# Two-layer trunk with attention, convolution and squared-ReLU MLP branches, final norm

A Trainium2 kernel in Tile, and a series of changes to it. Each change is traced through the code, then its result is given.

The kernel runs two layers over 256 tokens of width 1024 and ends with a norm over each token. Weights arrive in chunks of 1024 columns as `raw`, are split into a high part `whi` and a remainder `wlo`, and feed the tensor engine, which accumulates the products in PSUM banks. Engine calls are first recorded as ops; `Plan.place` then orders them by dependencies, slots, keys and estimated costs and issues them in that order. Tiles get their slots by tag when they are first placed, and the framework derives the semaphores between engines from the accesses. The last half of the final projection is done in three parts, so that the norm's sums of squares can follow each part and the stores each token block.

## The inputs

The reference program's inputs, by name, type and shape:

~~~text
x: float32 [1, 256, 1024]
positions: int32 [1, 256]
rel_bias: float32 [32, 8]
g_final: float32 [1024]
g_mix: float32 [2, 1024]
w_in: float32 [2, 1024, 5280]
swa_sinks: float32 [2, 8]
g_q_norm: float32 [2, 256]
w_q_up: float32 [2, 256, 768]
g_kv_norm: float32 [2, 128]
w_kv_up: float32 [2, 128, 1024]
w_dw: float32 [2, 31, 1, 512]
b_dw: float32 [2, 512]
g_conv_ln: float32 [2, 512]
b_conv_ln: float32 [2, 512]
w_branch: float32 [2, 3, 512, 1024]
w_out: float32 [2, 1024, 1024]
g_mlp: float32 [2, 1024]
w_up: float32 [2, 1024, 4096]
w_down: float32 [2, 4096, 1024]
~~~

## The kernel

This version passes the check below. Parts that the changes do not touch are left out, as marked.

~~~python
import heapq
from contextlib import ExitStack, contextmanager
import numpy as np
import concourse.bacc as bacc
import concourse.bass as bass
import concourse.tile as tile
from concourse import mybir
from concourse._compat import with_exitstack
F32 = mybir.dt.float32
F32R = mybir.dt.float32r
BF16 = mybir.dt.bfloat16
I32 = mybir.dt.int32
AF = mybir.ActivationFunctionType
ALU = mybir.AluOpType
AX = mybir.AxisListType
PSUM = bass.MemoryType.PSUM
P = 128
DEPTH, S, D, DFF = 2, 256, 1024, 4096
EPS = 1e-6
NEG = -1e30
QA, KA, UB, GB, CQ, CKV, GATE = 0, 512, 768, 1280, 1792, 2048, 2208
GMIX, GMLP, BDW, GLN, BLN, GQ, GKV, NVEC = 0, 8, 16, 20, 24, 28, 30, 31
C_ID, C_FOLD, C_MASK, C_BLK, C_FREQ, C_TURN, C_SIGN, C_MID, C_HALF, NCONST = (
    0, 128, 256, 512, 544, 545, 546, 547, 548, 549)
LAST = 4
START, WINDOW, WINDOW_COLUMNS = 0.55, 3.4133, 3150.0
SCALE_C = float(96 ** -0.5)
SLOTS = {
# ... lines 29 to 33 left out
SPLIT = {
# ... lines 35 to 37 left out
EVAC = {
# ... lines 39 to 41 left out
PLACE = {
# ... lines 43 to 45 left out
K = {"bias": 10, "dist": -4, "small": 5, "rope": -17}
# ... lines 47 to 50 left out
PATIENCE = {"PE": 0.0, "ACT": 0.001, "DVE": 0.006, "POOL": 0.0, "DMA": 0.0}
FLOOR = {"rope": 12.0, "dist": 20.0}
# ... lines 53 to 76 left out
class View:
    __slots__ = ("tile", "ap", "chain")
    def __init__(self, t, ap, chain=()):
        self.tile, self.ap, self.chain = t, ap, chain
    def _via(self, name, *args, **kw):
        return View(self.tile, getattr(self.ap, name)(*args, **kw), self.chain + ((name, args, kw),))
    def __getitem__(self, index):
        return self._via("__getitem__", index)
    def rearrange(self, pattern, **kw):
        return self._via("rearrange", pattern, **kw)
    def unsqueeze(self, axis):
        return self._via("unsqueeze", axis)
    def to_broadcast(self, shape):
        return self._via("to_broadcast", shape)
    def bitcast(self, dtype):
        return self._via("bitcast", dtype)
    @property
    def shape(self):
        return self.ap.shape
    @property
    def dtype(self):
        return self.ap.dtype
    def free_size(self):
        return self.ap.free_size()
    def box(self):
# ... lines 102 to 119 left out
    def real(self):
        a = self.tile.place()
        for name, args, kw in self.chain:
            a = getattr(a, name)(*args, **kw)
        return a
class VTile:
    def __init__(self, plan, shape, dtype, name, tag, pool, real=None):
        self.plan, self.shape, self.dtype, self.name, self.tag, self.pool, self.got = plan, shape, dtype, name, tag, pool, real
        self.row_bytes = int(np.prod(shape[1:])) * mybir.dt.size(dtype)
        self.psum = pool == "psum"
        self.log, self.left, self.held, self.seq = [], 0, real is not None, None
    def place(self):
        if self.got is None:
            bufs = SLOTS["sm"] if self.pool == "small" else SLOTS[self.tag]
            self.got = self.plan.pools[self.pool].tile(self.shape, self.dtype, name=self.name, tag=self.tag, bufs=bufs)
        return self.got
class Key:
    __slots__ = ("pos", "terms")
    def __init__(self, pos, **terms):
        self.pos, self.terms = float(pos), terms
    def __add__(self, n):
        return Key(self.pos + n, **self.terms)
    def value(self):
        return self.pos + sum(f * K[name] for name, f in self.terms.items())
# ... lines 144 to 146 left out
LATENCY = {
# ... lines 148 to 153 left out
class Plan:
    def __init__(self, tc, pools):
        self.tc, self.pools = tc, pools
        self.ops, self.key, self.joined, self.names, self.floor = [], Key(0), None, 0, 0.0
        self.shapes = bacc.Bacc("TRN2", target_bir_lowering=False, num_devices=1)
    def tile(self, shape, dtype, name, tag=None, pool="sbuf", real=None):
        self.names += 1
        t = VTile(self, shape, dtype, name, tag or name, pool, real)
        return View(t, self.shapes.dram_tensor(f"v{self.names}", shape, dtype, kind="Internal").ap())
    @contextmanager
    def at(self, key):
        old, self.key = self.key, key if isinstance(key, Key) else Key(key)
        yield
        self.key = old
    @contextmanager
    def not_before(self, us):
        self.floor = us
        yield
        self.floor = 0.0
    @contextmanager
    def together(self):
        self.joined = []
        yield
        self.joined = None
# ... lines 178 to 212 left out
    def place(self):
        for op in self.ops:
            op.rank = op.key.value()
            op.wait, op.ready = len(op.after), op.floor
            for o in op.after:
                o.next.append(op)
# ... lines 219 to 232 left out
        while True:
# ... lines 234 to 271 left out
            avail[op.engine].remove(op)
            order.append(op)
            op.first = t
            op.end = end
            for v in op.tiles:
                v.left -= 1
                if not v.left and v.got is None:
                    heapq.heappush(free[v.pool, v.tag], end + (2.0 if op.dma else 0.25 if v.psum else 0.15))
            for n in op.next:
                n.ready = max(n.ready, end + n.after[op])
                n.wait -= 1
                if not n.wait:
                    avail[n.engine].append(n)
        assert len(order) == len(self.ops), (len(order), len(self.ops))
        self.order, self.estimate = order, max(clock.values())
        with self.tc.manual_schedule():
            for op in order:
                for call in op.calls:
                    call()
class Engine:
    def __init__(self, plan, name, engine):
        self.plan, self.name, self.engine = plan, name, engine
    def __getattr__(self, op):
        fn = getattr(self.engine, op)
        def call(*args, **kw):
# ... lines 297 to 302 left out
            def issue():
                real = {k: v.real() if isinstance(v, View) else v for k, v in kw.items()}
                if op == "memset":
                    return fn(real["out"], real["value"])
                return fn(**real)
            self.plan.add(self.name, issue, getattr(self, "cost_" + self.name.lower())(op, kw), reads, writes,
                          self.columns(op, kw) if self.name == "PE" else 0.0)
        return call
    @staticmethod
    def columns(op, kw):
        w = kw["in_"] if op == "transpose" else kw["lhsT"]
        passes = 2 if op == "transpose" else 4 if w.dtype == F32 else 1
        return kw["out"].free_size() * (w.shape[0] / P) ** 2 * kw["out"].shape[0] / P * passes
    @staticmethod
    def cost_pe(op, kw):
        n = kw["out"].free_size()
        if op == "transpose":
            return 2 * n / 2400 + 0.002
        if kw["lhsT"].dtype == F32R:
            return max(n / 2400 + 0.0133, 0.112)
        passes = 4 if kw["lhsT"].dtype == F32 else 1
        if passes == 4 and n <= 2:
            return 0.21
        if kw["lhsT"].free_size() == 64:
            return 0.14 if passes == 4 else 0.08
        return passes * max(n, 55) / 2400 + 0.003
    @staticmethod
    def cost_dve(op, kw):
        src = kw.get("in_", kw.get("in0"))
        n = (src if op == "tensor_reduce" else kw["out"]).free_size()
        if op in ("tensor_copy", "tensor_scalar") and src.tile.psum is False:
            n /= 2 if mybir.dt.size(src.dtype) == 4 else 4
        pointers = sum(isinstance(kw.get(k), View) for k in ("scalar", "scalar1", "scalar2"))
        return n / 960 + 0.068 + 0.061 * pointers
    @staticmethod
    def cost_act(op, kw):
        n = kw["out"].free_size()
        pointers = sum(isinstance(kw.get(k), View) for k in ("scale", "bias", "accum_out"))
        if n == 1 and kw.get("func") in (AF.Sin, AF.Exp):
            return 1.38
        return n / 1200 + (0.052 if kw["in_"].tile.psum else 0.093) + 0.093 * pointers
    @staticmethod
    def cost_pool(op, kw):
        n = kw["out"].free_size()
        if kw.get("op") == ALU.pow:
            return 0.33 + 0.22 * n
        return 0.1 if op == "memset" else max(n * 2.1 / 960 + 0.1, 0.27)
    @staticmethod
    def cost_dma(op, kw):
        v = kw["out"] if isinstance(kw["out"], View) else kw["in_"]
        return max(v.free_size() * v.shape[0] * mybir.dt.size(v.dtype) / (290e3 if v.shape[0] == P else 230e3), 0.5)
@with_exitstack
def trunk(ctx: ExitStack, tc: tile.TileContext, A, out):
    nc = tc.nc
    const = ctx.enter_context(tc.tile_pool(name="const", bufs=1))
    pools = {
        "sbuf": ctx.enter_context(tc.tile_pool(name="sbuf", bufs=1)),
        "small": ctx.enter_context(tc.tile_pool(name="small", bufs=4)),
        "psum": ctx.enter_context(tc.tile_pool(name="psum", bufs=1, space=PSUM)),
    }
    scratch = ctx.enter_context(tc.tile_pool(name="scratch", bufs=1, space=bass.MemoryType.DRAM))
    plan = Plan(tc, pools)
    T, V, SC = Engine(plan, "PE", nc.tensor), Engine(plan, "DVE", nc.vector), Engine(plan, "ACT", nc.scalar)
    G, Q = Engine(plan, "POOL", nc.gpsimd), Engine(plan, "DMA", nc.sync)
    QA2 = Engine(plan, "DMA", nc.scalar)
    def keep(shape, dtype, name):
        return plan.tile(shape, dtype, name, real=const.tile(shape, dtype, name=name))
    def slab(dt, name, tag):
        return plan.tile([P, 4, 256], dt, name, tag)
    def two_parts():
        return plan.tile([P, 4, 2, S], F32R, "xp", "x")
    def row(name):
        return plan.tile([P, S], F32, name, "row")
    def tiny(n, name):
        return plan.tile([P, n], F32, name, pool="small")
    def bank(tag):
        return plan.tile([P, 512], F32, "bank_" + tag, tag, "psum")
    def bc(v, n, axis=1):
        a = v.unsqueeze(axis)
        shape = list(a.shape)
        shape[axis] = n
        return a.to_broadcast(shape)
    plan.key = Key(-50)
    cst = keep([P, NCONST], F32, "cst")
    x2 = keep([P, 2, D], F32, "x2")
    x = [x2[:, t, :] for t in range(2)]
    xin = A["x"].rearrange("o (t p) d -> p (o t) d", p=P)
    def load_x(c):
        (QA2 if c == 1 else Q).dma_start(out=x2[:, :, c * 256:(c + 1) * 256], in_=xin[:, :, c * 256:(c + 1) * 256])
    load_x(0)
    vec = keep([P, DEPTH * NVEC], F32, "vec")
    QA2.dma_start(out=vec, in_=A["vecs"])
    for c in range(1, 4):
        plan.key = Key(-20.5 + c)
        load_x(c)
    plan.key = Key(-18.5, small=1)
    posb = keep([P, S], I32, "posb")
    Q.dma_start(out=posb, in_=A["positions"].broadcast_to([P, S]))
    Q.dma_start(out=cst[:, P:], in_=A["consts"][:, P:])
    posc = keep([P, 2], I32, "posc")
    Q.dma_start(out=posc, in_=A["positions"].rearrange("o (t p) -> p (o t)", p=P))
    relb = keep([P, 8], F32, "relb")
    for k in range(4):
        Q.dma_start(out=relb[32 * k:32 * (k + 1)], in_=A["rel_bias"])
    wdw = keep([P, DEPTH, 4, 31], F32, "wdw")
    Q.dma_start(out=wdw, in_=A["w_dw"])
    sink = keep([P, DEPTH * 8], F32, "sink")
    Q.dma_start(out=sink, in_=A["swa_sinks"].rearrange("(o l) h -> o (l h)", o=1).broadcast_to([P, DEPTH * 8]))
    plan.key = Key(-45)
    ident = keep([P, P], F32, "ident")
    G.memset(ident, 0.0)
    G.affine_select(out=ident, in_=ident, compare_op=ALU.not_equal, fill=1.0, base=0, pattern=[[-1, P]], channel_multiplier=1)
    mask_pd = cst[:, C_MASK:C_MASK + 2 * P]
    identb = keep([P, P], BF16, "identb")
    maskb = keep([P, P], BF16, "maskb")
    ones = keep([P, 1], F32, "ones")
    mhalf = keep([P, 2], F32, "mhalf")
    warm = keep([P, 1], F32, "warm")
    warmb = keep([P, P], BF16, "warmb")
    V.memset(warmb, 0.0)
    def warm_up(n):
        bk = bank("mm")
        for _ in range(n):
            T.matmul(out=bk, lhsT=warmb, rhs=bc(warmb, 4), start=True, stop=True)
    warm_up(7)
    G.memset(warm, 0.0)
    SC.activation(warm, warm, AF.Sin)
    G.memset(mhalf, -0.5)
    G.memset(ones, 1.0)
    part = keep([P, P], F32, "part")
    G.memset(part, 1.0 / 512)
    plan.key = Key(-20)
    V.tensor_copy(out=identb, in_=ident)
    V.tensor_copy(out=maskb, in_=mask_pd[:, P:])
    nsink = keep([P, DEPTH * 8], F32, "nsink")
    G.tensor_scalar(out=nsink, in0=sink, scalar1=-1.0, scalar2=None, op0=ALU.mult)
    hvec = keep([P, DEPTH * NVEC], F32, "hvec")
    G.tensor_scalar(out=hvec, in0=vec, scalar1=0.5, scalar2=None, op0=ALU.mult)
    u = keep([P, 4, 30 + S], F32, "u")
    G.memset(u[:, :, 0:30], 0.0)
    turn = keep([P, S], F32, "turn")
    trig = keep([P, S], F32, "trig")
    biasT = keep([P, 8, 384], F32, "biasT")
    def pv(l, col):
        return vec[:, l * NVEC + col:l * NVEC + col + 1]
    def hv(l, col):
        return hvec[:, l * NVEC + col:l * NVEC + col + 1]
    def rope_table():
        work = slab(F32, "rope", "v")
        turns, ang, kh = work[:, 0, :], work[:, 1, :], work[:, 2, :]
        V.tensor_copy(out=ang, in_=posb)
        V.tensor_scalar(out=ang, in0=ang, scalar1=cst[:, C_FREQ:C_FREQ + 1], scalar2=None, op0=ALU.mult)
        V.tensor_scalar(out=turns, in0=ang, scalar1=1.0 / (2 * np.pi), scalar2=cst[:, C_TURN:C_TURN + 1],
                        op0=ALU.mult, op1=ALU.add)
        magic = 1.5 * 2.0 ** 23
# ... lines 458 to 479 left out
    def distances():
        n = plan.tile([P, 384], BF16, "dist_qk", "row")
        for kb in range(2):
            w = S - kb * P
            diff = plan.tile([P, w], I32, "diff", "row")
            G.tensor_tensor(out=diff, in0=posb[:, kb * P:], in1=posc[:, kb:kb + 1].to_broadcast([P, w]), op=ALU.subtract)
            V.tensor_scalar(out=n[:, 256 * kb:256 * kb + w], in0=diff, scalar1=0.0, scalar2=255.0, op0=ALU.max, op1=ALU.min)
        upper = plan.tile([P, P], BF16, "upper", "row")
# ... lines 488 to 491 left out
        far = plan.tile([P, S], BF16, "far", real=scratch.tile([P, S], BF16, name="far"))
# ... lines 493 to 506 left out
    def bias_table():
        rb = []
        rest = relb
        for i in range(3):
            piece = plan.tile([P, 8], BF16, f"rbp{i}", pool="small")
# ... lines 512 to 516 left out
            blk = plan.tile([P, 4, 8], BF16, f"rbb{i}", pool="small")
# ... lines 518 to 538 left out
    def plain(src, r0, rows, c0, cols):
        def load(dst):
            Q.dma_start(out=dst.rearrange("p (k c) -> p k c", c=cols),
                        in_=src[r0:r0 + rows, c0:c0 + cols].rearrange("(k p) c -> p k c", p=P))
        return load
    def two_columns(src, k, c0, c1):
        def load(dst):
            d = dst.rearrange("p (k j c) -> p k j c", k=2, j=2)
            w = src[k * 256:(k + 1) * 256, c0:2 * c1 - c0].rearrange("(k p) (j c) -> p k j c", p=P, j=2)[:, :, :, 0:256]
            for kk in range(2):
                Q.dma_start(out=d[:, kk], in_=w[:, kk])
        return load
    def swa_queries(src, k):
        def load(dst):
            d = dst.rearrange("p (k j h c) -> p k j h c", k=2, j=4, h=2)
            with plan.together():
                for h in range(2):
                    for kk in range(2):
                        Q.dma_start(out=d[:, kk, :, h, :], in_=src[(2 * k + kk) * P:(2 * k + kk + 1) * P, h * 256:(h + 1) * 256]
                                    .rearrange("p (j c) -> p j c", j=4))
        return load
    def low_rank_kv(src, k):
        def load(dst):
            d = dst.rearrange("p (k c) -> p k c", c=256)
            with plan.together():
                for o, c0, n in ((0, 0, 160), (160, 144, 16), (176, 128, 16)):
                    Q.dma_start(out=d[:, :, o:o + n],
                                in_=src[k * 512:(k + 1) * 512, CKV + c0:CKV + c0 + n].rearrange("(k p) c -> p k c", p=P))
        return load
    def query_up(src, k):
        def load(dst):
            d = dst.rearrange("p (h c) -> p h c", c=P)
            w = src[k * P:(k + 1) * P, :].rearrange("p (h c) -> p h c", c=96)
            with plan.together():
                for o, c0, n in ((0, 0, 96), (96, 80, 16), (112, 64, 16)):
                    Q.dma_start(out=d[:, :, o:o + n], in_=w[:, :, c0:c0 + n])
        return load
    def keys_values_up(src):
        def load(dst):
            with plan.together():
                for i in range(2):
                    Q.dma_start(out=dst[:, i * 512:(i + 1) * 512].rearrange("p (h c) -> p h c", c=64),
                                in_=src.rearrange("p (h c) -> p h c", c=P)[:, :, i * 64:(i + 1) * 64])
        return load
# ... lines 583 to 603 left out
    def begin(name, l):
        section[0] = f"{name}{l}"
    def chunk(rotary=False):
        i = used[0]
        used[0] += 1
        with plan.at(i - 20.0):
            raw = plan.tile([P, 1024], F32, "raw")
            loads[i](raw)
        with plan.at(Key(i, **{"split_" + section[0]: -1}) if i else Key(-12)):
            hi, lo = plan.tile([P, 1024], F32R, "whi"), plan.tile([P, 1024], F32R, "wlo")
            cuts = () if rotary else ((0, 512), (512, 1024)) if i == 0 else ((0, 1024),)
            for c0, c1 in cuts:
                a, b, c = (v[:, c0:c1] for v in (raw, hi, lo))
                SC.copy(out=b, in_=a)
                V.tensor_tensor(out=c, in0=a, in1=b, op=ALU.subtract)
            if rotary:
                a, b, c = (v.rearrange("p (k c) -> p k c", c=256) for v in (raw, hi, lo))
                SC.copy(out=b[:, :, 0:192], in_=a[:, :, 0:192])
                V.tensor_tensor(out=c[:, :, 0:P], in0=a[:, :, 0:P], in1=b[:, :, 0:P], op=ALU.subtract)
                V.tensor_tensor(out=b[:, :, 192:256], in0=a[:, :, P:192], in1=b[:, :, P:192], op=ALU.subtract)
        plan.key = Key(i)
        return hi, lo
    @contextmanager
    def evacuation():
        with plan.at(Key(used[0] - 1, **{"evac_" + section[0]: -1})):
            yield
    def halves(v):
        return v.rearrange("p (i s) -> p i s", s=S)
    def mm3(o, lh, ll, rh, rl, start, stop):
        with plan.together():
            T.matmul(out=o, lhsT=lh, rhs=rh, start=start, stop=False)
            T.matmul(out=o, lhsT=lh, rhs=rl, start=False, stop=False)
            T.matmul(out=o, lhsT=ll, rhs=rh, start=False, stop=stop)
    def split_out(src, hi, lo, scale=None):
        if scale is None:
            SC.copy(out=hi, in_=src)
            V.tensor_tensor(out=lo, in0=src, in1=hi, op=ALU.subtract)
        else:
            SC.activation(hi, src, AF.Copy, scale=scale)
            V.scalar_tensor_tensor(out=lo, in0=src, scalar=scale, in1=hi.bitcast(F32), op0=ALU.mult, op1=ALU.subtract)
    def feature_major(xh, xl):
        banks = [bank("mm"), bank("mm")]
        for k in range(4):
            hi, lo = chunk()
            for ct in range(4):
                o = banks[ct // 2][:, (ct % 2) * 256:(ct % 2 + 1) * 256]
                for kk in range(2):
                    kt = 2 * k + kk
                    cs = slice(kk * 512 + ct * P, kk * 512 + (ct + 1) * P)
                    mm3(o, hi[:, cs], lo[:, cs], xh[kt // 4][:, kt % 4, :], xl[kt // 4][:, kt % 4, :],
                        kt == 0 and ct % 2 == 0, kt == 7 and ct % 2 == 1)
        return banks
    def feature_pairs(xp):
        banks = [bank(t) for t in ("mm", "mm", "ps", "ps")]
        for k in range(4):
            hi, lo = chunk()
            cts = [(ct,) for ct in range(4)] if k == 3 else [range(4)]
            for some in cts:
                for short in (False, True):
                    for ct in some:
                        for kk in range(2):
                            kt = 2 * k + kk
                            cs = slice(kk * 512 + ct * P, kk * 512 + (ct + 1) * P)
                            both = xp[kt // 4][:, kt % 4, :, :]
                            if short:
                                T.matmul(out=banks[ct][:, 0:S], lhsT=lo[:, cs], rhs=both[:, 0, :], start=False, stop=kt == 7)
                            else:
                                T.matmul(out=banks[ct], lhsT=hi[:, cs], rhs=both.rearrange("p a s -> p (a s)"), start=kt == 0,
                                         stop=False)
        return banks
    def token_major(banks, nchunk, kt0, ah, al, first, last):
        for k in range(nchunk):
            hi, lo = chunk()
            for t in range(2):
                for kk in range(2):
                    kt = kt0 + 2 * k + kk
                    ts = slice(t * P, (t + 1) * P)
                    cs = slice(kk * 512, (kk + 1) * 512)
                    mm3(banks[t], ah[kt // 4][:, kt % 4, ts], al[kt // 4][:, kt % 4, ts], hi[:, cs], lo[:, cs],
                        first and k == 0 and kk == 0, last and k == nchunk - 1 and kk == 1)
    def squares(c, ss, *ts):
        for t in ts or range(2):
            junk = plan.tile([P, 512], BF16, "junk")
            SC.activation(junk, x[t][:, c * 512:(c + 1) * 512], AF.Square, accum_out=ss[:, 2 * t + c:2 * t + c + 1])
    def norm_half(l, gcol, c, xp, ss):
        xh, xl = xp[:, :, 0, :], xp[:, :, 1, :]
        for pair in range(2):
            ps = bank(("ps", "yb")[pair])
            for kk in range(2):
                kt = c * 4 + pair * 2 + kk
                for t in range(2):
                    T.transpose(out=ps[:, kk * 256 + t * P:kk * 256 + (t + 1) * P], in_=x[t][:, kt * P:(kt + 1) * P],
                                identity=ident)
            for kk in range(2):
                kt = c * 4 + pair * 2 + kk
                split_out(ps[:, kk * 256:(kk + 1) * 256], xh[:, kt % 4, :], xl[:, kt % 4, :], pv(l, gcol + kt))
        with plan.at(plan.key + 2):
            squares(c, ss)
    def norm_stats(ss):
        s3 = ss.rearrange("p (t c) -> p t c", c=2)
        s2 = tiny(2, "s2")
        G.tensor_tensor(out=s2, in0=s3[:, :, 0], in1=s3[:, :, 1], op=ALU.add)
        G.tensor_scalar(out=s2, in0=s2, scalar1=1.0 / D, scalar2=EPS, op0=ALU.mult, op1=ALU.add)
        r = tiny(2, "rstd")
        G.tensor_tensor(out=r, in0=s2, in1=mhalf, op=ALU.pow)
        return r
    def across(o, r):
        for t in range(2):
            T.transpose(out=o[:, t * P:(t + 1) * P], in_=r[:, t:t + 1].to_broadcast([P, P]), identity=ident)
    def attend(scores_of, v_of, soft, yh, yl, name, l, st):
        for qb in range(2):
            L = (qb + 1) * P
            nh = 512 // L
            y = bank("yb")
            for g in range(8 // nh):
                heads = list(range(g * nh, (g + 1) * nh))
                f = (2 * qb + g) / 5
                plan.key = Key(st["base"], **{f"{name}_{l}": 1 - f, f"{name}_end{l}": f})
                ps = bank("ps")
                with plan.together():
                    scores_of(ps, qb, heads)
                p = soft(ps, qb, heads)
                tp = bank("tp")
                blocks = [p[:, h * L + kb * P:h * L + (kb + 1) * P] for kb in range(qb + 1) for h in range(nh)]
                with plan.together():
                    for i, v in enumerate(blocks):
                        T.transpose(out=tp[:, i * P:(i + 1) * P], in_=v, identity=ident)
                pT = plan.tile([P, 512], F32, "pT")
                SC.copy(out=pT, in_=tp)
                with plan.together():
                    for i, h in enumerate(heads):
                        for kb in range(qb + 1):
                            b = kb * nh + i
                            half = 64 * (h % 2)
                            T.matmul(out=y[half:half + 64, (h // 2) * P:(h // 2 + 1) * P], lhsT=v_of(kb, h),
                                     rhs=pT[:, b * P:(b + 1) * P], start=(kb == 0), stop=(kb == qb))
            qs = slice(qb * P, (qb + 1) * P)
            split_out(y.rearrange("p (c q) -> p c q", q=P), yh[:, :, qs], yl[:, :, qs])
    def normalize(p3, den, heads):
        rinv = tiny(len(heads), "rinv")
        V.reciprocal(out=rinv, in_=den)
        for i in range(len(heads)):
            SC.activation(p3[:, i, :], p3[:, i, :], AF.Copy, scale=rinv[:, i:i + 1])
    def swa(l, st):
        qT, kT, vA, rs8 = st["qT"], st["kT"], st["vA"], st["rs8"]
        yh, yl = slab(F32R, "ya_h", "y"), slab(F32R, "ya_l", "y")
        st["y"][0] = (yh, yl)
        def scores(ps, qb, heads):
            L = (qb + 1) * P
            for i, h in enumerate(heads):
                pr = slice(64 * (h // 4), 64 * (h // 4) + 64)
                T.matmul(out=ps[:, i * L:(i + 1) * L], lhsT=qT[pr, h % 4, qb * P:(qb + 1) * P], rhs=kT[pr, 0:L],
                         start=True, stop=True)
        def soft(ps, qb, heads):
            L = (qb + 1) * P
            h0, h1 = heads[0], heads[-1] + 1
            sinks = slice(l * 8 + h0, l * 8 + h1)
            p = plan.tile([P, 512], F32, "p")
            p3 = p.rearrange("p (h k) -> p h k", k=L)
            b = biasT[:, h0:h1, 0:P] if qb == 0 else biasT[:, h0:h1, P:3 * P]
            V.scalar_tensor_tensor(out=p3, in0=ps.rearrange("p (h k) -> p h k", k=L), scalar=rs8[:, qb:qb + 1], in1=b,
                                   op0=ALU.mult, op1=ALU.add)
            nm, den, es = tiny(h1 - h0, "nm"), tiny(h1 - h0, "den"), tiny(h1 - h0, "es")
            V.tensor_reduce(out=nm, in_=p3, axis=AX.X, op=ALU.max, negate=True)
            V.tensor_tensor(out=nm, in0=nm, in1=nsink[:, sinks], op=ALU.min)
            for i in range(h1 - h0):
# ... lines 770 to 772 left out
            V.tensor_tensor(out=den, in0=den, in1=es, op=ALU.add)
            normalize(p3, den, heads)
            return p
        attend(scores, lambda kb, h: vA[:, kb, 64 * (h // 4):64 * (h // 4) + 64], soft, yh, yl, "a", l, st)
    def mla(l, st):
        ssq = bank("ps")
        for i, v in enumerate((st["sqc"][:, 0, :], st["sqk"])):
            for t in range(2):
                T.matmul(out=ssq[:, 2 * i + t:2 * i + t + 1], lhsT=v[:, t * P:(t + 1) * P], rhs=ones, start=True, stop=True)
        r4, s4, rc = tiny(4, "r4"), tiny(4, "s4"), tiny(4, "rc")
        V.tensor_copy(out=r4.rearrange("p (a b) -> p a b", b=2), in_=bc(st["rstd"], 2))
        V.tensor_tensor(out=s4, in0=ssq[:, 0:4], in1=r4, op=ALU.mult)
        V.tensor_tensor(out=s4, in0=s4, in1=r4, op=ALU.mult)
        for i, n in enumerate((256, 128)):
            ab = slice(2 * i, 2 * i + 2)
            G.tensor_scalar(out=s4[:, ab], in0=s4[:, ab], scalar1=1.0 / n, scalar2=EPS, op0=ALU.mult, op1=ALU.add)
            G.tensor_tensor(out=s4[:, ab], in0=s4[:, ab], in1=mhalf, op=ALU.pow)
        V.tensor_tensor(out=rc, in0=s4, in1=r4, op=ALU.mult)
        ps = bank("ps")
        with plan.together():
            across(ps[:, 0:256], rc[:, 0:2])
            across(ps[:, 256:512], rc[:, 2:4])
# ... lines 795 to 837 left out
        def scores(ps, qb, heads):
            L = (qb + 1) * P
            for i, h in enumerate(heads):
                T.matmul(out=ps[:, i * L:(i + 1) * L], lhsT=qT[h // 4][:, h % 4, qb * P:(qb + 1) * P],
                         rhs=kT[h // 4][:, h % 4, 0:L], start=(i == 0), stop=False)
            T.matmul(out=ps.rearrange("p (h k) -> p h k", k=L)[:, :, qb * P:(qb + 1) * P], lhsT=identb,
                     rhs=bc(maskb, len(heads)), start=False, stop=True)
        def soft(ps, qb, heads):
            L = (qb + 1) * P
# ... lines 847 to 851 left out
            p = plan.tile([P, 512], F32, "p")
# ... lines 853 to 858 left out
    def conv(l, st, base):
# ... lines 860 to 873 left out
        def pairs(v):
            s2 = plan.tile([P, 512], F32, "pairs", "p")
            V.tensor_tensor(out=halves(s2), in0=v[:, 0:2, :], in1=v[:, 2:4, :], op=ALU.add)
            return halves(s2)
# ... lines 878 to 917 left out
    for l in range(DEPTH):
# ... lines 919 to 932 left out
        for g in range(2):
            bk = feature_major(xh, xl)
            with evacuation():
                gate, a = plan.tile([P, 512], F32, "p"), plan.tile([P, 512], F32, "pT")
# ... lines 937 to 1033 left out
        begin("out", l)
        ss = tiny(4, "ss")
        xg = []
        for c in range(2):
            bk = [bank("mm"), bank("mm")]
            token_major(bk, 4, 0, mh, ml, True, True)
            with evacuation():
                for t in range(2):
                    xs = x[t][:, c * 512:(c + 1) * 512]
                    V.tensor_tensor(out=xs, in0=bk[t], in1=xs, op=ALU.add)
                xg.append(two_parts())
                norm_half(l, GMLP, c, xg[c], ss)
        rstd = norm_stats(ss)
        rstd2 = tiny(2, "rstd2")
        G.tensor_tensor(out=rstd2, in0=rstd, in1=rstd, op=ALU.mult)
        begin("mu", l)
        hh, hl = [], []
        for f in range(8):
            bk = feature_pairs(xg)
            with evacuation():
                fh, fl = (slab(F32R, n, "ggygyaaa"[f]) for n in ("fh", "fl"))
                for i in range(2):
                    rel = plan.tile([P, 512], F32, "rel", "p")
                    rest = plan.tile([P, 512], F32, "rest", "pT")
                    for j in range(2):
                        js = slice(j * S, (j + 1) * S)
                        SC.copy(out=rest[:, js], in_=bk[2 * i + j][:, S:])
                        V.tensor_tensor(out=rel[:, js], in0=bk[2 * i + j][:, 0:S], in1=rest[:, js], op=ALU.add)
                    V.scalar_tensor_tensor(out=rel, in0=rel, scalar=0.0, in1=rel, op0=ALU.max, op1=ALU.mult)
                    split_out(halves(rel), fh[:, 2 * i:2 * i + 2, :], fl[:, 2 * i:2 * i + 2, :])
            hh.append(fh)
            hl.append(fl)
        begin("md", l)
        ss = tiny(4, "ss")
        xg = []
        for c in range(2):
            if c == 1 and l == DEPTH - 1:
                break
            bk = [bank("mm"), bank("mm")]
            token_major(bk, 16, 0, hh, hl, True, True)
            with evacuation():
                for t in range(2):
                    xs = x[t][:, c * 512:(c + 1) * 512]
                    V.scalar_tensor_tensor(out=xs, in0=bk[t], scalar=rstd2[:, t:t + 1], in1=xs, op0=ALU.mult, op1=ALU.add)
                if l + 1 < DEPTH:
                    xg.append(two_parts())
                    norm_half(l + 1, GMIX, c, xg[c], ss)
    ov = out.rearrange("o (t p) d -> t (o p) d", p=P)
    gf = plan.tile([P, D], F32, "gf", "x")
    with evacuation():
        Q.dma_start(out=gf, in_=A["g_final"].rearrange("(o d) -> o d", o=1).broadcast_to([P, D]))
        G.tensor_scalar(out=gf, in0=gf, scalar1=float(D ** 0.5), scalar2=None, op0=ALU.mult)
        pre = []
        for t in range(2):
            squares(0, ss, t)
            p = tiny(1, f"pre{t}")
            V.tensor_scalar(out=p, in0=ss[:, 2 * t:2 * t + 1], scalar1=D * EPS, scalar2=None, op0=ALU.add)
            V.tensor_tensor(out=x[t][:, 0:512], in0=x[t][:, 0:512], in1=gf[:, 0:512], op=ALU.mult)
            pre.append(p)
    parts = [(0, 0, 512), (1, 0, 256), (1, 256, 512)]
    bk = [bank("mm") for _ in parts]
    def last(k, part):
        hi, lo = w[k]
        t, c0, c1 = part
        for kk in range(2):
            kt = 2 * k + kk
            ts = slice(t * P, (t + 1) * P)
            cs = slice(kk * 512 + c0, kk * 512 + c1)
            mm3(bk[parts.index(part)][:, 0:c1 - c0], hh[kt // 4][:, kt % 4, ts], hl[kt // 4][:, kt % 4, ts], hi[:, cs], lo[:, cs],
                kt == 0, kt == 31)
    w = {}
    for k in range(16 - LAST):
# ... lines 1106 to 1110 left out
    for i, part in enumerate(parts):
        t, c0, c1 = part
        plan.key = Key(used[0] - 1)
        for k in range(16 - LAST, 16):
            last(k, part)
        xs = x[t][:, 512 + c0:512 + c1]
        V.scalar_tensor_tensor(out=xs, in0=bk[i][:, 0:c1 - c0], scalar=rstd2[:, t:t + 1], in1=xs, op0=ALU.mult, op1=ALU.add)
        junk = plan.tile([P, 512], BF16, "junk")
        sq = tiny(1, f"sq{i}")
        SC.activation(junk[:, 0:c1 - c0], xs, AF.Square, accum_out=sq)
        p = tiny(1, f"sum{i}")
        V.tensor_tensor(out=p, in0=sq, in1=pre[t], op=ALU.add)
        pre[t] = p
        if c1 == 512:
            rstd = tiny(1, f"rstd{t}")
            G.tensor_tensor(out=rstd, in0=p, in1=mhalf[:, 0:1], op=ALU.pow)
            for j in range(2):
                xs = x[t][:, 512 + 256 * j:768 + 256 * j]
                V.scalar_tensor_tensor(out=xs, in0=xs, scalar=rstd, in1=gf[:, 512 + 256 * j:768 + 256 * j], op0=ALU.mult,
                                       op1=ALU.mult)
                xs = x[t][:, 256 * j:256 * (j + 1)]
                SC.activation(xs, xs, AF.Copy, scale=rstd)
            for j, q in ((2, Q), (0, Q), (3, Q), (1, QA2)):
                q.dma_start(out=ov[t][:, 256 * j:256 * (j + 1)], in_=x[t][:, 256 * j:256 * (j + 1)])
    plan.place()
    return plan
def arrange(inputs):
    a = {k: np.ascontiguousarray(inputs[k]) for k in (
        "x", "positions", "rel_bias", "g_final", "w_in", "swa_sinks", "w_q_up", "w_kv_up", "w_branch", "w_out",
        "w_up", "w_down")}
    cols = []
    for l in range(DEPTH):
        for k in ("g_mix", "g_mlp", "b_dw", "g_conv_ln", "b_conv_ln", "g_q_norm", "g_kv_norm"):
            cols.append(np.asarray(inputs[k])[l].reshape(-1, P).T)
    a["vecs"] = np.ascontiguousarray(np.concatenate(cols, axis=1))
    w = np.asarray(inputs["w_dw"])[:, :, 0, :].reshape(DEPTH, 31, 4, P)
    a["w_dw"] = np.ascontiguousarray(w.transpose(3, 0, 2, 1))
    a["consts"] = shape_constants()
    return a
def kernel(**inputs):
    from concourse.bass_utils import run_bass_kernel_spmd
    arrays = arrange(inputs)
    nc = bacc.Bacc("TRN2", target_bir_lowering=False, num_devices=1)
    aps = {k: nc.dram_tensor(f"in_{k}", a.shape, mybir.dt.from_np(a.dtype), kind="ExternalInput").ap()
           for k, a in arrays.items()}
    out = nc.dram_tensor("out", (1, S, D), F32, kind="ExternalOutput").ap()
    with tile.TileContext(nc) as tc:
        trunk(tc, aps, out)
    r = run_bass_kernel_spmd(nc, [{f"in_{k}": a for k, a in arrays.items()}], core_ids=[0])
    return r.results[0]["out"]
~~~

## The check

Each version is built for the chip and then run in the instruction-level simulator with its race detector on. The run must end, and the outputs must be finite and agree with the reference within bounds. A version can fail by a data race (a PSUM bank conflict among them), a semaphore race, a deadlock, NaN or inf, wrong values, a read of memory that it has not written, or a refusal by the build. The simulator fills memory that was never written with NaN and refuses most reads of bytes that still belong to an earlier tile. Tile gives a tile its slot at its first write; tiles of one tag take their slots in the order in which the code first writes them, while other ready work may be reordered; a deadlock over slots is found when the kernel is built.

## Change 1, to the kernel above

This one passes the check and is taken as given; a later change starts from it.

~~~diff
--- before.py
+++ after.py
@@ -614,7 +614,10 @@
             cuts = () if rotary else ((0, 512), (512, 1024)) if i == 0 else ((0, 1024),)
             for c0, c1 in cuts:
                 a, b, c = (v[:, c0:c1] for v in (raw, hi, lo))
-                SC.copy(out=b, in_=a)
+                if i == 0:
+                    V.tensor_copy(out=b, in_=a)
+                else:
+                    SC.copy(out=b, in_=a)
                 V.tensor_tensor(out=c, in0=a, in1=b, op=ALU.subtract)
             if rotary:
                 a, b, c = (v.rearrange("p (k c) -> p k c", c=256) for v in (raw, hi, lo))
@@ -657,19 +660,14 @@
         banks = [bank(t) for t in ("mm", "mm", "ps", "ps")]
         for k in range(4):
             hi, lo = chunk()
-            cts = [(ct,) for ct in range(4)] if k == 3 else [range(4)]
-            for some in cts:
-                for short in (False, True):
-                    for ct in some:
-                        for kk in range(2):
-                            kt = 2 * k + kk
-                            cs = slice(kk * 512 + ct * P, kk * 512 + (ct + 1) * P)
-                            both = xp[kt // 4][:, kt % 4, :, :]
-                            if short:
-                                T.matmul(out=banks[ct][:, 0:S], lhsT=lo[:, cs], rhs=both[:, 0, :], start=False, stop=kt == 7)
-                            else:
-                                T.matmul(out=banks[ct], lhsT=hi[:, cs], rhs=both.rearrange("p a s -> p (a s)"), start=kt == 0,
-                                         stop=False)
+            for ct in range(4):
+                for kk in range(2):
+                    kt = 2 * k + kk
+                    cs = slice(kk * 512 + ct * P, kk * 512 + (ct + 1) * P)
+                    both = xp[kt // 4][:, kt % 4, :, :]
+                    with plan.together():
+                        T.matmul(out=banks[ct], lhsT=hi[:, cs], rhs=both.rearrange("p a s -> p (a s)"), start=kt == 0, stop=False)
+                        T.matmul(out=banks[ct][:, 0:S], lhsT=lo[:, cs], rhs=both[:, 0, :], start=False, stop=kt == 7)
         return banks
     def token_major(banks, nchunk, kt0, ah, al, first, last):
         for k in range(nchunk):
~~~

## Change 2, to the kernel above

~~~diff
--- before.py
+++ after.py
@@ -1119,7 +1119,7 @@
         sq = tiny(1, f"sq{i}")
         SC.activation(junk[:, 0:c1 - c0], xs, AF.Square, accum_out=sq)
         p = tiny(1, f"sum{i}")
-        V.tensor_tensor(out=p, in0=sq, in1=pre[t], op=ALU.add)
+        V.tensor_scalar(out=p, in0=sq, scalar1=1.0 / D, scalar2=pre[t], op0=ALU.mult, op1=ALU.add)
         pre[t] = p
         if c1 == 512:
             rstd = tiny(1, f"rstd{t}")
@@ -1130,8 +1130,8 @@
                                        op1=ALU.mult)
                 xs = x[t][:, 256 * j:256 * (j + 1)]
                 SC.activation(xs, xs, AF.Copy, scale=rstd)
-            for j, q in ((2, Q), (0, Q), (3, Q), (1, QA2)):
-                q.dma_start(out=ov[t][:, 256 * j:256 * (j + 1)], in_=x[t][:, 256 * j:256 * (j + 1)])
+            for j in (2, 0, 3, 1):
+                Q.dma_start(out=ov[t][:, 256 * j:256 * (j + 1)], in_=x[t][:, 256 * j:256 * (j + 1)])
     plan.place()
     return plan
 def arrange(inputs):
~~~

The final sum of squares now multiplies `sq` by `1.0 / D` before adding `pre[t]`, and all output stores go through `Q`. Two things are to be checked: whether `sq` times `1.0 / D` and `pre[t]` are in the same units, matching the factor in `gf`, and whether each store on `Q` reads `x[t]` only after its last write.

`pre[t]` begins as `ss[:, 2 * t:2 * t + 1]` plus `D * EPS`, a sum of 512 squares plus 0.001024. `gf` is multiplied by `float(D ** 0.5)`, which is 32, so `rstd` must be the inverse root of the sum over all 1024 columns. The new line adds `sq` times `1.0 / D`. The squares of the second half enter at 1/1024 of their weight, in the one part of token block 0 and in both parts of token block 1. `ALU.pow` with `mhalf` thus sees little more than the first half's sum. With halves of equal size the argument is about half of the needed one, and `rstd` is about 1.41 times too large.

The four stores for each `t` read slices of 256 columns. Slices 2 and 3 are last written by `V.scalar_tensor_tensor`, slices 0 and 1 by `SC.activation`, all recorded before the store loop. The framework takes its waits from these accesses on either queue, and the destinations are disjoint, so this place holds. What the stores carry is scaled by the wrong `rstd` in every column.

Verdict: it gives wrong values.

Result: the version gave wrong values.

~~~text
output 0 (1, 256, 1024): relative error 4.172e-01 (under 2e-2 is asked for); farthest at (0, 109, 973): 6.659908294677734 for 4.658546447753906
~~~

## Change 3, on top of change 1

This one passes the check and is taken as given; some later changes start from it.

~~~diff
--- before.py
+++ after.py
@@ -318,8 +318,6 @@
         n = kw["out"].free_size()
         if op == "transpose":
             return 2 * n / 2400 + 0.002
-        if kw["lhsT"].dtype == F32R:
-            return max(n / 2400 + 0.0133, 0.112)
         passes = 4 if kw["lhsT"].dtype == F32 else 1
         if passes == 4 and n <= 2:
             return 0.21
@@ -345,12 +343,12 @@
     def cost_pool(op, kw):
         n = kw["out"].free_size()
         if kw.get("op") == ALU.pow:
-            return 0.33 + 0.22 * n
-        return 0.1 if op == "memset" else max(n * 2.1 / 960 + 0.1, 0.27)
+            return 0.23 + 0.2 * n
+        return n * 2.1 / 960 + 0.1
     @staticmethod
     def cost_dma(op, kw):
         v = kw["out"] if isinstance(kw["out"], View) else kw["in_"]
-        return max(v.free_size() * v.shape[0] * mybir.dt.size(v.dtype) / (290e3 if v.shape[0] == P else 230e3), 0.5)
+        return max(v.free_size() * v.shape[0] * mybir.dt.size(v.dtype) / (352e3 if v.shape[0] == P else 230e3), 0.5)
 @with_exitstack
 def trunk(ctx: ExitStack, tc: tile.TileContext, A, out):
     nc = tc.nc
@@ -364,7 +362,6 @@
     plan = Plan(tc, pools)
     T, V, SC = Engine(plan, "PE", nc.tensor), Engine(plan, "DVE", nc.vector), Engine(plan, "ACT", nc.scalar)
     G, Q = Engine(plan, "POOL", nc.gpsimd), Engine(plan, "DMA", nc.sync)
-    QA2 = Engine(plan, "DMA", nc.scalar)
     def keep(shape, dtype, name):
         return plan.tile(shape, dtype, name, real=const.tile(shape, dtype, name=name))
     def slab(dt, name, tag):
@@ -388,10 +385,11 @@
     x = [x2[:, t, :] for t in range(2)]
     xin = A["x"].rearrange("o (t p) d -> p (o t) d", p=P)
     def load_x(c):
-        (QA2 if c == 1 else Q).dma_start(out=x2[:, :, c * 256:(c + 1) * 256], in_=xin[:, :, c * 256:(c + 1) * 256])
+        Q.dma_start(out=x2[:, :, c * 256:(c + 1) * 256], in_=xin[:, :, c * 256:(c + 1) * 256])
     load_x(0)
+    Q.dma_start(out=cst[:, C_ID:C_ID + P], in_=A["consts"][:, C_ID:C_ID + P])
     vec = keep([P, DEPTH * NVEC], F32, "vec")
-    QA2.dma_start(out=vec, in_=A["vecs"])
+    Q.dma_start(out=vec, in_=A["vecs"])
     for c in range(1, 4):
         plan.key = Key(-20.5 + c)
         load_x(c)
@@ -409,9 +407,7 @@
     sink = keep([P, DEPTH * 8], F32, "sink")
     Q.dma_start(out=sink, in_=A["swa_sinks"].rearrange("(o l) h -> o (l h)", o=1).broadcast_to([P, DEPTH * 8]))
     plan.key = Key(-45)
-    ident = keep([P, P], F32, "ident")
-    G.memset(ident, 0.0)
-    G.affine_select(out=ident, in_=ident, compare_op=ALU.not_equal, fill=1.0, base=0, pattern=[[-1, P]], channel_multiplier=1)
+    ident = cst[:, C_ID:C_ID + P]
     mask_pd = cst[:, C_MASK:C_MASK + 2 * P]
     identb = keep([P, P], BF16, "identb")
     maskb = keep([P, P], BF16, "maskb")
@@ -1080,12 +1076,11 @@
     gf = plan.tile([P, D], F32, "gf", "x")
     with evacuation():
         Q.dma_start(out=gf, in_=A["g_final"].rearrange("(o d) -> o d", o=1).broadcast_to([P, D]))
-        G.tensor_scalar(out=gf, in0=gf, scalar1=float(D ** 0.5), scalar2=None, op0=ALU.mult)
         pre = []
         for t in range(2):
             squares(0, ss, t)
             p = tiny(1, f"pre{t}")
-            V.tensor_scalar(out=p, in0=ss[:, 2 * t:2 * t + 1], scalar1=D * EPS, scalar2=None, op0=ALU.add)
+            V.tensor_scalar(out=p, in0=ss[:, 2 * t:2 * t + 1], scalar1=1.0 / D, scalar2=EPS, op0=ALU.mult, op1=ALU.add)
             V.tensor_tensor(out=x[t][:, 0:512], in0=x[t][:, 0:512], in1=gf[:, 0:512], op=ALU.mult)
             pre.append(p)
     parts = [(0, 0, 512), (1, 0, 256), (1, 256, 512)]
@@ -1117,7 +1112,7 @@
         sq = tiny(1, f"sq{i}")
         SC.activation(junk[:, 0:c1 - c0], xs, AF.Square, accum_out=sq)
         p = tiny(1, f"sum{i}")
-        V.tensor_tensor(out=p, in0=sq, in1=pre[t], op=ALU.add)
+        V.tensor_scalar(out=p, in0=sq, scalar1=1.0 / D, scalar2=pre[t], op0=ALU.mult, op1=ALU.add)
         pre[t] = p
         if c1 == 512:
             rstd = tiny(1, f"rstd{t}")
@@ -1128,8 +1123,8 @@
                                        op1=ALU.mult)
                 xs = x[t][:, 256 * j:256 * (j + 1)]
                 SC.activation(xs, xs, AF.Copy, scale=rstd)
-            for j, q in ((2, Q), (0, Q), (3, Q), (1, QA2)):
-                q.dma_start(out=ov[t][:, 256 * j:256 * (j + 1)], in_=x[t][:, 256 * j:256 * (j + 1)])
+            for j in (2, 0, 3, 1):
+                Q.dma_start(out=ov[t][:, 256 * j:256 * (j + 1)], in_=x[t][:, 256 * j:256 * (j + 1)])
     plan.place()
     return plan
 def arrange(inputs):
~~~

## Change 4, to the kernel above

~~~diff
--- before.py
+++ after.py
@@ -1087,7 +1087,7 @@
         for t in range(2):
             squares(0, ss, t)
             p = tiny(1, f"pre{t}")
-            V.tensor_scalar(out=p, in0=ss[:, 2 * t:2 * t + 1], scalar1=D * EPS, scalar2=None, op0=ALU.add)
+            V.tensor_scalar(out=p, in0=ss[:, 2 * t:2 * t + 1], scalar1=1.0 / D, scalar2=EPS, op0=ALU.mult, op1=ALU.add)
             V.tensor_tensor(out=x[t][:, 0:512], in0=x[t][:, 0:512], in1=gf[:, 0:512], op=ALU.mult)
             pre.append(p)
     parts = [(0, 0, 512), (1, 0, 256), (1, 256, 512)]
~~~

The first-half term `pre[t]` of the final norm becomes `ss` times `1.0 / D` plus `EPS`, in place of `ss` plus `D * EPS`. Two things are to be checked: whether `pre[t]` and the `sq` added to it later are in the same units, and whether `rstd` computed from their sum matches the factor `D ** 0.5` in `gf`.

The new `pre[t]` is `ss[:, 2 * t:2 * t + 1]` times 1/1024 plus 1e-6: a share of a mean. Later `V.tensor_tensor(out=p, in0=sq, in1=pre[t], op=ALU.add)` adds `sq` as it comes from `accum_out`, a plain sum of squares. Token block 0 adds one such sum over 512 columns, and token block 1 adds two over 256 columns each. The two operands differ in unit by a factor of 1024, and the first half of the row all but vanishes from `p`.

`gf` carries `float(D ** 0.5)`, which is 32. The product of `rstd` and `gf` is the norm only if `p` is the sum of 1024 squares plus `D * EPS`. Here `p` is the second half's sum plus 1/1024 of the first half's. For a row whose halves have equal sums, `p` is about half of what the factor 32 expects, and its power of −0.5 is about 1.41 times too large. `rstd` multiplies both halves, through `V.scalar_tensor_tensor` and `SC.activation`, so the whole row is stored too large.

Verdict: it gives wrong values.

Result: the version gave wrong values.

~~~text
output 0 (1, 256, 1024): relative error 4.143e-01 (under 2e-2 is asked for); farthest at (0, 64, 122): 6.583615303039551 for 4.459878444671631
~~~

## Change 5, on top of change 3

~~~diff
--- before.py
+++ after.py
@@ -343,12 +343,12 @@
     def cost_pool(op, kw):
         n = kw["out"].free_size()
         if kw.get("op") == ALU.pow:
-            return 0.23 + 0.2 * n
-        return n * 2.1 / 960 + 0.1
+            return 0.33 + 0.22 * n
+        return 0.1 if op == "memset" else max(n * 2.1 / 960 + 0.1, 0.27)
     @staticmethod
     def cost_dma(op, kw):
         v = kw["out"] if isinstance(kw["out"], View) else kw["in_"]
-        return max(v.free_size() * v.shape[0] * mybir.dt.size(v.dtype) / (352e3 if v.shape[0] == P else 230e3), 0.5)
+        return max(v.free_size() * v.shape[0] * mybir.dt.size(v.dtype) / (290e3 if v.shape[0] == P else 230e3), 0.5)
 @with_exitstack
 def trunk(ctx: ExitStack, tc: tile.TileContext, A, out):
     nc = tc.nc
~~~

The planner's cost estimates for the pool engine and for DMA return to their earlier formulas; no issued operation is edited. Two things are to be checked: whether the order that `plan.place` derives from the new costs lets every tile obtain its slot without a deadlock, and whether that order still respects every `op.after` dependency.

The edited formulas return estimated times: a two-element pool op other than a power or a memset goes from 0.104 to 0.27, and a transfer over 128 partitions is rated at 290e3 in place of 352e3. Whether a tile gets a slot does not depend on such times. Tiles of one tag are first written in code order, so the m-th tile of a tag with n slots waits until m − n earlier ones are released. A release is `v.left` reaching zero, a count of placed ops. Placing one op can make others ready and can never undo readiness. The ops that can be placed are then the same under any costs, and the version it starts from places all of them. No tile is left without a slot.

`op.wait` starts at `len(op.after)` and falls by one when a predecessor has been appended to `order`. Only at zero does `avail[n.engine].append(n)` run. Every predecessor therefore stands earlier in `order`, `assert len(order) == len(self.ops)` demands that none is missing, and the calls are issued in that order. Waits between engines come from the accesses, not from estimates, so each dependency is kept.

Verdict: it passes the check.

Result: the version passed the check.

## Change 6, to the kernel above

~~~diff
--- before.py
+++ after.py
@@ -318,8 +318,6 @@
         n = kw["out"].free_size()
         if op == "transpose":
             return 2 * n / 2400 + 0.002
-        if kw["lhsT"].dtype == F32R:
-            return max(n / 2400 + 0.0133, 0.112)
         passes = 4 if kw["lhsT"].dtype == F32 else 1
         if passes == 4 and n <= 2:
             return 0.21
@@ -345,8 +343,8 @@
     def cost_pool(op, kw):
         n = kw["out"].free_size()
         if kw.get("op") == ALU.pow:
-            return 0.33 + 0.22 * n
-        return 0.1 if op == "memset" else max(n * 2.1 / 960 + 0.1, 0.27)
+            return 0.23 + 0.2 * n
+        return n * 2.1 / 960 + 0.1
     @staticmethod
     def cost_dma(op, kw):
         v = kw["out"] if isinstance(kw["out"], View) else kw["in_"]
~~~

The planner loses its separate cost for `F32R` matmuls and uses simpler costs for pool operations; no issued operation is edited. Two things are to be checked: whether the order that `plan.place` derives from these costs lets every tile obtain its slot without a deadlock, and whether accumulating matmuls into one PSUM bank keep their required order.

`cost_pe` now rates an `F32R` matmul of 512 columns at 0.216 in place of 0.227, and `cost_pool` rates a two-element op other than a power or a memset at 0.104 in place of 0.27. Slots are granted by counts. Tiles of one tag are first written in code order, so the m-th tile of a tag with n slots needs m − n releases among the earlier ones, and a release is `v.left` at zero after the tile's last op is placed. An op once ready stays ready whatever is placed before it, so the set that can be placed does not depend on estimates. The given kernel places every op from the same tiles and edges, and so does this one.

The three matmuls of `mm3` are joined under `plan.together()` and issued in turn by `for call in op.calls`. Between ops, `plan.add` gets `reads` and `writes` apart from the cost, so `op.after` has the same edges. `place` makes an op available only when `n.wait` is zero. The accumulating chains keep the edges they had, and `order` obeys them.

Verdict: it passes the check.

Result: the version passed the check.

## Change 7, on top of change 3

~~~diff
--- before.py
+++ after.py
@@ -348,7 +348,7 @@
     @staticmethod
     def cost_dma(op, kw):
         v = kw["out"] if isinstance(kw["out"], View) else kw["in_"]
-        return max(v.free_size() * v.shape[0] * mybir.dt.size(v.dtype) / (352e3 if v.shape[0] == P else 230e3), 0.5)
+        return max(v.free_size() * v.shape[0] * mybir.dt.size(v.dtype) / (290e3 if v.shape[0] == P else 230e3), 0.5)
 @with_exitstack
 def trunk(ctx: ExitStack, tc: tile.TileContext, A, out):
     nc = tc.nc
@@ -362,6 +362,7 @@
     plan = Plan(tc, pools)
     T, V, SC = Engine(plan, "PE", nc.tensor), Engine(plan, "DVE", nc.vector), Engine(plan, "ACT", nc.scalar)
     G, Q = Engine(plan, "POOL", nc.gpsimd), Engine(plan, "DMA", nc.sync)
+    QA2 = Engine(plan, "DMA", nc.scalar)
     def keep(shape, dtype, name):
         return plan.tile(shape, dtype, name, real=const.tile(shape, dtype, name=name))
     def slab(dt, name, tag):
@@ -1076,6 +1077,7 @@
     gf = plan.tile([P, D], F32, "gf", "x")
     with evacuation():
         Q.dma_start(out=gf, in_=A["g_final"].rearrange("(o d) -> o d", o=1).broadcast_to([P, D]))
+        G.tensor_scalar(out=gf, in0=gf, scalar1=float(D ** 0.5), scalar2=None, op0=ALU.mult)
         pre = []
         for t in range(2):
             squares(0, ss, t)
~~~

The DMA cost estimate returns to the lower bandwidth, `QA2` is defined again, and `gf` is again multiplied by `D ** 0.5` on the pool engine. Two things are to be checked: whether the order planned with the new `cost_dma` lets every tile obtain its slot, and whether the factor in `gf` matches the scale of `rstd` computed from `pre` and `sq`.

`cost_dma` gives only an estimated time. A slot returns when `v.left` reaches zero, a count of placed ops, and tiles of one tag are first written in code order, so a slower estimate cannot take a slot from a tile that would get one. The added `G.tensor_scalar` works in place on `gf`, after its load and before its readers, and asks for no further slot. `QA2` is defined but no line uses it, so it records nothing. The first place holds.

In the version it starts from, `pre[t]` is `ss` times `1.0 / D` plus `EPS`, and each `sq` is multiplied by `1.0 / D` before it is added. `p` is therefore the mean of 1024 squares plus `EPS`, and `rstd` is already the complete inverse root. The edit multiplies `gf` by `float(D ** 0.5)`, which is 32, a factor that belongs to an `rstd` taken from a sum. Columns 0:512 meet `gf` in `V.tensor_tensor`, columns 512:1024 in `V.scalar_tensor_tensor`. Each of the 1024 outputs of a token leaves 32 times too large.

Verdict: it gives wrong values.

Result: the version gave wrong values.

~~~text
output 0 (1, 256, 1024): relative error 3.100e+01 (under 2e-2 is asked for); farthest at (0, 109, 973): 149.07095336914062 for 4.658546447753906
~~~
